# A change to a kernel

A Trainium2 kernel in raw Bass. Each change is traced through the code before it is run; then its result is given, and at the end why.

## The inputs

From the reference program:

~~~python
D_MODEL = 2048
BATCH = 1
SEQ = 256
DEPTH = 1
CHUNK = 64
H_A = 8
DK_A = 128
DV_A = 128
D_A = H_A * DK_A
H_B = 8
DH_B = 128
D_B = H_B * DH_B
N_PAST_CHUNKS = 8
BAND = N_PAST_CHUNKS + 1
REL_FUTURE = CHUNK - 1
REL_PAST = 2 * CHUNK - 1
N_REL = REL_FUTURE + REL_PAST + 1
D_FF = -(-8 * D_MODEL // (3 * 256)) * 256
N_IN = 4 * D_A + 3 * D_B + 2 * D_MODEL
EPS = 1e-6
N_MIXERS = 3
EXPAND = 2
D_INNER = EXPAND * D_MODEL
CHUNK_2 = 128
A_GROUPS = 8
A_GROUP_DIM = D_INNER // A_GROUPS
B_GROUPS = 8
B_GROUP_DIM = D_INNER // B_GROUPS
POOL_WINDOWS = (2, 4, 8, 16)
C_GROUPS = len(POOL_WINDOWS)
C_GROUP_DIM = D_INNER // C_GROUPS
_drawn_inputs = setup_inputs
def setup_inputs(seed=0):
    out = dict(first_inputs(seed))
    for name, value in second_inputs(seed + 1).items():
        if name != "x":
            out[name + "_2"] = value
    return out
def setup_inputs(seed=0):
    import zlib
    import numpy as np
    out = dict(_drawn_inputs(seed))
    spreads = {}
    factors = {'b_gate': 8.0,
     'norm_mix': 5.113,
     'norm_ffn': 15.246,
     'hgrn_lb_logits': 2.679,
     'hgrn_out_gain': 7.382,
     'q_gain': 8.0,
     'k_gain': 8.0,
     'rel_bias': 22.373,
     'a_v_gain_2': 59.624,
     'a_norm_2': 8.0,
     'a_b_s_2': 8.0}
    for name, (base, spread) in spreads.items():
        noise = np.random.default_rng([zlib.crc32(name.encode()), seed]).standard_normal(out[name].shape)
        drawn = base * np.exp(spread * noise) if base else spread * noise
        out[name] = __import__('jax').numpy.asarray(drawn.astype(out[name].dtype))
    for name, factor in factors.items():
        out[name] = (out[name] * factor).astype(out[name].dtype)
    return out
~~~

## The kernel

This version passes the check below. Parts that the changes do not touch are left out, as marked.

~~~python
from contextlib import ExitStack
import concourse.bass as bass
from concourse import mybir
ALU = mybir.AluOpType
ACT = mybir.ActivationFunctionType
F32 = mybir.dt.float32
F32R = mybir.dt.float32r
AX_X = mybir.AxisListType.X
P = 128
T = 256
TB = T // P
D = 2048
# ... lines 13 to 27 left out
NB = 512
UK = 2
RING = 4
LEVELS = 8
MASKED = 7
EXT = 384
MIXED = (2, 4, 6)
MIXED_FIRST = (4, 6)
MIXED_OUT = ((4, 8, 12, 16), (10, 14, 18))
# ... lines 37 to 42 stand in the diff
        self.first, self.stride = first, stride
        self.operand = operand
        self.pair = 2 * self.units
        assert self.pair % RING == 0
    def place(self, j):
        return (j // 2, j % 2) if self.form == "D" else (j % self.units, j // self.units)
class Chain:
    def __init__(self, eng, sem):
        self.eng, self.sem, self.base, self.step, self.at = eng, sem, 0, 0, 0
# ... lines 52 to 62 left out
def build(nc, x, w_in, b_gate, norm_mix, norm_ffn, lb_logits, out_gain, q_gain, k_gain, rel_bias,
# ... lines 64 to 66 left out
    with ctx:
# ... lines 68 to 79 left out
        raw = new("raw", [RING, UK, NB])
        w_hi = new("w_hi", [RING, UK, NB], F32R)
        w_lo = new("w_lo", [RING, UK, NB], F32R)
# ... lines 83 to 107 left out
        ax_two = at("ax_two", [UK, T], shared + 56 * KB)
# ... lines 109 to 116 left out
        a_two = at("a_two", [UK, T], shared + 56 * KB)
# ... lines 118 to 122 left out
        ff_hi = at("ff_hi", [PLACES, UK, T], a_at + 8 * KB, F32R)
        ff_lo = at("ff_lo", [PLACES, UK, T], a_at + 24 * KB, F32R)
# ... lines 125 to 127 left out
        y_hi = at("y_hi", [RING, UK, T], shared + 60 * KB, F32R)
        y_lo = at("y_lo", [RING, UK, T], shared + 68 * KB, F32R)
# ... lines 130 to 157 left out
        small = new("small", [64])
# ... lines 159 to 167 left out
        eps_c, gq_c = small[:, 0:1], small[:, 1:2]
        ssx, rx = small[:, 2:4], small[:, 4:6]
        mneg, psum_, rsum = small[:, 6:8], small[:, 8:10], small[:, 10:12]
        rv, rf = small[:, 12:14], small[:, 14:16]
        ssv = small[:, 16:32].rearrange("p (b g) -> p b g", b=TB)
        ssf = small[:, 32:40].rearrange("p (b g) -> p b g", b=TB)
        head_scale = small[:, 32:40]
        tot = small[:, 40:42]
        mpos = small[:, 42:44]
        ssx2 = small[:, 16:20].rearrange("p (b c) -> p b c", b=TB)
        r_tok = small[:, 44:46]
        head_sq = small[:, 16:16 + TB * H]
        r_x = at("r_x", [1, T], total_at)
        gp = ctx.enter_context(nc.psum_tensor("gp", [P, 2, 2, NB], F32))
        mx = ctx.enter_context(nc.psum_tensor("mx", [P, 4, NB], F32))
        turn_a, turn_b = mx[:, 2:4].rearrange("p a n -> p (a n)"), mx[:, 2:4].rearrange("p a (c t) -> p (a c) t", c=2)
        ext = nc.dram_tensor("ext", [H, EXT], F32, kind="Internal").ap()
        hankel = nc.dram_tensor("hankel", [H, P, T], F32, kind="Internal").ap()
        def sem(name):
            return ctx.enter_context(nc.semaphore(name))
# ... lines 188 to 193 stand in the diff
        op_ready = sem("op_ready")
        tile_turned = sem("tile_turned")
        tile_hi = sem("tile_hi")
        y_ready = sem("y_ready")
        scale_ready = sem("scale_ready")
        s_summed = sem("s_summed")
        s_hi_ready = sem("s_hi_ready")
# ... lines 201 to 211 left out
        z_done = sem("z_done")
# ... lines 213 to 296 left out
        S = [
            Segment(w_in, "T", 2, D, (0, NB), 2 * NB, a_op),
            Segment(w_in, "N", 1, D, (2 * DM, 2 * DM + NB), 2 * NB, a_op),
            Segment(w_in, "D", 1, D, (6 * DM, 6 * DM + NB), 2 * NB, a_op),
            Segment(w_in, "N", 1, D, (3 * DM, 3 * DM + NB), 2 * NB, a_op),
            Segment(w_in, "N", 2, D, (4 * DM, 4 * DM + NB), 2 * NB, a_op),
# ... lines 303 to 313 left out
        QF, IV, AV, G_IN, QK, GATES, PROJ_A, PROJ_B, OUT, FFN_IN, FFN_OUT, V_IN, UG_IN, Y_FIRST, Y_LAST = range(len(S))
        unit0, block0 = [0], [0]
        for s in S:
            unit0.append(unit0[-1] + s.steps * s.pair)
            block0.append(block0[-1] + s.steps * 2)
        OPS = {QF: DT, PROJ_A: H, PROJ_B: H, OUT: DT, FFN_IN: DT, V_IN: DT}
        ALONE = (QF, OUT, FFN_IN, V_IN)
# ... lines 321 to 325 left out
        TURN_M, TURN_H2, TURN_FF, TURN_H3, TURN_Y = 0, 4, 8, 8 + S[FFN_IN].steps, 12 + S[FFN_IN].steps
# ... lines 327 to 339 left out
        def mixed(k, i):
            if k == AV:
                return MIXED
            if k == FFN_OUT:
# ... lines 344 to 346 left out
            if isinstance(i, int) and i == 0 and k != UG_IN:
# ... lines 348 to 350 left out
        for k in (AV, FFN_IN, FFN_OUT, V_IN, UG_IN, Y_FIRST):
# ... lines 352 to 355 left out
        def pairs(k, i, n):
            if isinstance(i, int) and i == 0:
# ... lines 358 to 361 left out
        def tiles_ahead(k, i, j):
            ends_soon = isinstance(i, int) and i == S[k].steps - 1 and j >= S[k].pair - RING
            n = (j + RING) % S[k].pair
            if k == Y_LAST and not ends_soon:
                return Y_LAST, n % S[k].units * UK, j % RING
            if k == Y_FIRST and ends_soon:
                return Y_LAST, n * UK, j % RING
            if (k == Y_FIRST or k == UG_IN and ends_soon) and n % 2 == 0:
                return Y_FIRST, n // 2 * UK, n // 2 % PLACES
            if (k == FFN_OUT and not ends_soon or k == FFN_IN and ends_soon) and n % 2 == 0:
                return FFN_OUT, n // 2 * UK, place_of(i if k == FFN_OUT and j + RING == n else (i + 1) * (k == FFN_OUT), n // 2)
            return None
        def place_of(i, u):
# ... lines 375 to 380 stand in the diff
        block = ctx.enter_context(nc.Block())
        @block.sync
        def _(sp):
            def load_x(q):
                cols = slice(q * NB, (q + 1) * NB)
                for b in range(TB):
                    sp.dma_start(x_tok[:, b, cols], x[b * P:(b + 1) * P, cols]).then_inc(x_in[q], 16)
            load_x(0)
            def load(k, i):
                s = S[k]
                for j in range(s.pair):
                    if (k, i) == (0, 0) and j in (2, 4):
                        load_x(j // 2)
                        if j == 4:
# ... lines 395 to 400 stand in the diff
                    src = src.rearrange("(k p) n -> p k n", p=P)
                    if (k, i, j) == (0, 0, 0):
                        sp.dma_start(raw[:, 0, 0], src[:, 0]).then_inc(first_in, 16)
                        sp.dma_start(raw[:, 0, 1], src[:, 1]).then_inc(raw_in[0], 16)
                        continue
                    sp.dma_start(raw[:, j % RING], src).then_inc(raw_in[j % RING], 16)
            load(0, 0)
            with sp.Fori(1, S[0].steps) as i:
                load(0, i)
            for k in range(1, len(S)):
# ... lines 411 to 417 stand in the diff
                sp.wait_ge(rows, count)
                sp.dma_start(out[b * P:(b + 1) * P, cols], x_tok[:, b, cols]).then_inc(out_done, 16)
            sp.wait_ge(out_done, 16 * 5)
        @block.gpsimd
        def _(pool):
            own = Chain(pool, gp_self)
            own.link(pool.memset(ident[:], 0.0))
            pool.affine_select(out=ident[:], in_=ident[:], compare_op=ALU.not_equal, fill=1.0, base=0,
# ... lines 426 to 468 left out
            with pool.Fori(0, H // 2 - 1) as i:
# ... lines 470 to 479 left out
            pool.wait_ge(val_ready, 2)
            with pool.Fori(0, H) as h:
                pool.wait_ge(s_done, h + 1)
                pool.wait_ge(qk_copied, 8)
                pool.tensor_copy(q_head[:], g_a[:, 1, bass.ds(h, 1)].rearrange("p a t -> p (a t)")).then_inc(head_ready, 1)
                pool.wait_ge(exp_done, h + 1)
                pool.dma_start(hank[:], hankel[bass.ds(h, 1)].rearrange("a p t -> p (a t)")).then_inc(hank_in, 16)
# ... lines 487 to 492 stand in the diff
            with pool.Fori(0, G) as g:
                pool.wait_ge(sv_done, g + 1)
                pool.tensor_copy(v_one[:], v_g[:, bass.ds(g, 1)].rearrange("p a b n -> p (a b) n")).then_inc(v_one_in, 1)
            pool.wait_ge(unit_used, unit0[Y_FIRST])
            pool.dma_start(gain_fin[:, 0], final_norm.partition_broadcast(P)).then_inc(gain_in, 16)
# ... lines 498 to 507 stand in the diff
                        act.wait_ge(tile_hi, TURN_FF + (t + 1) // 4 + 1)
                    else:
                        act.wait_ge(y_ready, (t + 1) // 4 + 1)
                    act.activation(S[k].operand[0][:, place], (ff if k == FFN_OUT else y_all)[:, t:t + UK], ACT.Copy)
# ... lines 512 to 518 stand in the diff
                    if not (last and j >= s.pair - RING):
                        ahead(k, i, j)
                    if j % s.units == s.units - 1 and not (last and j == s.pair - 1):
                        b = j // s.units
                        act.wait_ge(unit_used, after(k, i, j + 1))
                        evac(i, b)
                    if mid is not None:
                        mid(i, j)
            def run(k, evac, per=0, final=False, mid=None, begin=0, end=None):
                steps = (S[k].steps if end is None else end) - final
                if steps - begin == 1:
                    step(k, begin, evac, mid=mid)
                else:
                    with act.Fori(begin, steps) as i:
# ... lines 533 to 541 left out
            act.activation(small[:, 62:63], eps_c, ACT.Copy)
            act.wait_ge(vec_ready, 1)
            def x_hi(g):
                act.wait_ge(turned, g + 1)
                for m in (2 * g, 2 * g + 1):
                    ins = act.activation(a_hi[:, m], mx[:, g % 4, (m % 2) * T:(m % 2 + 1) * T], ACT.Copy, scale=col(GAIN_MIX + m))
# ... lines 548 to 550 left out
            act.activation(w_hi[:, 0, 0], raw[:, 0, 0], ACT.Copy).then_inc(first_hi, 1)
            act.wait_ge(raw_in[0], 16)
            act.activation(w_hi[:, 0, 1], raw[:, 0, 1], ACT.Copy).then_inc(hi_ready, 1)
            x_hi(1)
            split(1, 16, None)
            x_hi(2)
            x_hi(3)
            split(2, 16, None)
            split(3, 16, None)
            act.sem_inc(o_copied, 1)
            act.sem_inc(exp_done, 1)
            def rms(dst, src, dim):
                return act.activation(dst, src, ACT.Sqrt, scale=1.0 / dim, bias=eps_c[0:dst.shape[0]])
            def x_squares(c):
# ... lines 565 to 568 left out
                act.sem_inc(x_squared, 1)
# ... lines 570 to 581 left out
            def x_sums_hi(i, j):
                if j in X_SUMS:
                    n = X_SUMS.index(j)
                    act.wait_ge(sx_summed, n + 1)
                    act.activation(sx_hi[:, n], sx_sum[:], ACT.Copy).then_inc(sx_hi_ready, 1)
            run(QF, none, mid=x_root, end=1)
# ... lines 588 to 606 left out
            def double_ahead(k, i, j):
                u, half = (j + RING) // 2, j % 2
                if u in mixed(k, i) and half == 1:
                    n = mixed(k, i).index(u)
# ... lines 611 to 614 left out
                    act.activation(t_of(k)[1][:], t_of(k)[0][:], ACT.Copy).then_inc(t_hi_ready, 1)
                    if k in (FFN_OUT, Y_FIRST):
                        act.wait_ge(sf_summed, sums_made(k, i, n))
                        act.activation(sf_hi[:], sf_sum[:], ACT.Copy).then_inc(sf_hi_ready, 1)
                else:
                    ahead(k, i, j)
            def parts(k, i):
                act.wait_ge(unit_used, after(k, i, last_unit(k, i) + 1))
# ... lines 623 to 625 left out
                act.activation(c_of(k)[:, 1], mx[:, 1], ACT.Copy).then_inc(parts_copied, 1)
# ... lines 627 to 640 left out
            def second_out(i, half):
# ... lines 642 to 644 left out
                act.sem_inc(val_ready, 1)
                if half == 1:
                    act.sem_inc(parts_read, 1)
# ... lines 648 to 651 left out
            def cross_copy(h):
                act.wait_ge(prod_done, h * 3 + 4)
                act.wait_ge(pv_done, h + 1)
                act.activation(p_t[:, P:2 * P], mx[:, 3, 0:P], ACT.Copy).then_inc(cross_copied, 1)
            def out_copy(h):
                act.wait_ge(pv_done, h + 2)
                act.activation(q_a[:, h], mx[:, 3, T:2 * T], ACT.Copy).then_inc(o_copied, 1)
# ... lines 659 to 675 left out
            def qk_copy(n, r):
                act.wait_ge(qk_turned, 2 * n + r + 1)
                h0 = 4 * (n % 2) + 2 * r
                act.activation(g_a[:, 1 + n // 2, h0:h0 + 2].rearrange("p a t -> p (a t)"), mx[:, 2], ACT.Copy,
                               scale=(gq_c, vec[:, 1, K_GAIN:K_GAIN + 1])[n // 2]).then_inc(qk_copied, 1)
# ... lines 681 to 730 left out
            def attention(i, j):
# ... lines 732 to 737 left out
                if u == 2:
                    act.wait_ge(pt_done, h + 1)
                    act.activation(p_t[:], mx[:, 1, 0:3 * P], ACT.Copy).then_inc(pt_copied, 1)
                if u == 3:
                    act.wait_ge(pv_done, h + (H + 2))
                    act.activation(g_a[:, 1, bass.ds(h, 1)].rearrange("p a t -> p (a t)"), mx[:, 3, T:2 * T], ACT.Copy).then_inc(o_copied, 1)
# ... lines 744 to 748 left out
            act.wait_ge(unit_used, unit0[PROJ_A])
            act.wait_ge(o_copied, 2 * H + 1)
            for c in range(2):
                act.activation(a_hi[:, 4 * c:4 * c + 4], q_b[:, 4 * c:4 * c + 4], ACT.Copy).then_inc(op_hi, 4)
# ... lines 753 to 758 left out
            def merged_hi(n):
                act.wait_ge(tile_turned, TURN_M + n + 1)
                act.activation(m_hi[:, 4 * n:4 * n + 4], turn_b, ACT.Copy).then_inc(tile_hi, 1)
# ... lines 762 to 773 left out
            def squares(n):
# ... lines 775 to 778 left out
                if n == 3:
                    act.sem_inc(sq_ready, 1)
            def stat_hi(n, turn, gain):
# ... lines 782 to 784 left out
                if n:
                    act.wait_ge(op_ready, op0[FFN_IN if turn == TURN_H2 else V_IN] + 4 * n)
# ... lines 787 to 789 left out
            def mixed_hi(n, turn):
                act.wait_ge(s_summed, n + (3 if turn == TURN_H3 else 0))
                act.activation(s_hi[:, n - 1], s_sum[:], ACT.Copy).then_inc(s_hi_ready, 1)
            def residual(k, turn, gain):
# ... lines 794 to 796 left out
                def mid(i, j):
                    units = S[k].units
                    n = 2 * i + j // units - 1
                    if k == OUT and (i, j) == (0, 1):
                        merged_hi(3)
                    if j % units == 1 and n >= 0:
                        squares(n)
                    if j % units == 2 and n >= 0:
                        stat_hi(n, turn, gain)
                    if j % units == 5 and n >= 1:
                        mixed_hi(n, turn)
# ... lines 808 to 824 left out
            def ff_copy(i):
                act.wait_ge(tile_turned, i + (TURN_FF + 1))
                act.activation(ff[:, bass.ds(i * 4, 4)].rearrange("p a t -> p (a t)"), turn_a, ACT.Copy).then_inc(tile_hi, 1)
# ... lines 828 to 856 left out
            def fo_first(i, j):
                if j == 3:
                    ff_copy(S[FFN_IN].steps - 1)
            def fo_second(i, j):
                rows_hi(0, j - 1)
            double_step(FFN_OUT, 0, None, fo_first)
            double_step(FFN_OUT, 1, None, fo_second)
            def v_first(i, j):
# ... lines 865 to 870 left out
                if j == 2:
                    act.wait_ge(ws_turned, 1)
                    act.activation(ws_t[:, 1].rearrange("p g n -> p (g n)"), mx[:, 0:2].rearrange("p a n -> p (a n)"),
                                   ACT.Copy).then_inc(ws_copied, 1)
            def v_out(i, half):
                dst = [v_g[:, bass.ds(i * 2 + half, 1), t].rearrange("p a n -> p (a n)") for t in range(TB)]
                for t, c in enumerate(((0, 3), (2, 1))[half]):
                    own.link(act.activation(dst[t], c_part[:, c], ACT.Gelu_apprx_tanh, scale=r_tok[:, t:t + 1]))
                if half == 1:
                    act.sem_inc(parts_read, 1)
# ... lines 881 to 887 left out
            with act.Fori(1, S[V_IN].steps) as i:
# ... lines 889 to 891 left out
            act.sem_inc(sums, 1)
            def ug(i, half):
                for t, c in enumerate(((0, 3), (2, 1))[half]):
                    ins = act.activation(c_part[:, c], c_part[:, c], (ACT.Gelu_apprx_tanh, ACT.Silu)[half],
                                         scale=r_tok[:, t:t + 1])
                if half == 1:
                    ins.then_inc(ug_acted, 1)
            def sv_copy(g):
                act.wait_ge(sv_done, g + 2)
                if not isinstance(g, int) or g:
                    act.wait_ge(y_ready, g)
                for c in range(4):
                    ins = act.activation(y_one[:, c], mx[:, c // 2, (c % 2) * T:(c % 2 + 1) * T], ACT.Copy,
                                         scale=vec[:, 0, bass.ds(g * 4 + (V_GAIN + c), 1)])
                ins.then_inc(sv_copied, 1)
            def w_copy(g):
                act.wait_ge(tile_turned, g + (TURN_Y + 1))
                act.activation(w_turned.rearrange("p a t -> p (a t)"), turn_a, ACT.Copy).then_inc(tile_hi, 1)
# ... lines 910 to 920 left out
            with act.Fori(2, G - 1) as i:
# ... lines 922 to 935 left out
            def block_squares(n):
                fin_square(n, 0)
                own.link(fin_square(n, 1))
                act.sem_inc(fin_squared, 1)
# ... lines 940 to 945 left out
            for t in range(TB):
                own.link(fin_square(3, t))
                act.sem_inc(fin_squared, 1)
                act.wait_ge(sums2, 4 + t)
                rms(rf[:, t:t + 1], tot[:, t:t + 1], D).then_inc(rstd_ready, 1)
            act.wait_ge(scale_ready, 3)
            act.activation(x_tok[:, 1, LAST_A], x_tok[:, 1, LAST_A], ACT.Copy, scale=rf[:, 1:2]).then_inc(rows_a, 1)
# ... lines 953 to 960 stand in the diff
                    hi, lo = S[k].operand
                    dve.tensor_tensor(lo[:, place], src, hi[:, place].bitcast(F32), ALU.subtract)
                dve.tensor_tensor(w_lo[:, slot], raw[:, slot], w_hi[:, slot], ALU.subtract).then_inc(lo_ready, 1)
            def ends(k, i, j):
                return k == OUT and (i, j) == (S[k].steps - 1, S[k].pair - 1)
            def step(k, i, evac, last=False, mid=None):
                s = S[k]
                for j in range(s.pair):
                    if not (last and j >= s.pair - RING):
                        if ends(k, i, j):
                            dve.wait_ge(unit_used, after(k, i, j + 1))
                            evac(i, 1)
                        split(j % RING, after(k, i, RING + j + 1), tiles_ahead(k, i, j))
                    if j % s.units == s.units - 1 and not ends(k, i, j) and not (last and j == s.pair - 1):
                        b = j // s.units
                        dve.wait_ge(unit_used, after(k, i, j + 1))
# ... lines 977 to 979 left out
            def run(k, evac, per=0, final=False, mid=None, begin=0, end=None):
                steps = (S[k].steps if end is None else end) - final
                if steps - begin == 1:
                    step(k, begin, evac, mid=mid)
                else:
                    with dve.Fori(begin, steps) as i:
# ... lines 986 to 992 left out
            dve.memset(small[:, 0:1], EPS).then_inc(warm, 1)
            dve.memset(ones[:], 1.0).then_inc(warm, 1)
            dve.memset(gp[:, 0, 0, 0:1], 0.0).then_inc(bank_free[0], 1)
            dve.memset(gp[:, 1, 0, 0:1], 0.0).then_inc(bank_free[1], 1)
            dve.wait_ge(vec_t, 1)
            dve.tensor_copy(vec[:, 0, 0:DT], gp[:, 1, 0, 0:DT]).then_inc(vec_ready, 1)
# ... lines 999 to 1007 left out
            dve.tensor_tensor(w_lo[:, 0, 0], raw[:, 0, 0], w_hi[:, 0, 0], ALU.subtract).then_inc(first_lo, 1)
            dve.wait_ge(hi_ready, 1)
            dve.tensor_tensor(w_lo[:, 0, 1], raw[:, 0, 1], w_hi[:, 0, 1], ALU.subtract).then_inc(lo_ready, 1)
            x_lo(1)
            split(1, 2)
            x_lo(2)
            x_lo(3)
            split(2, 3)
            split(3, 4)
            dve.sem_inc(p_ready, 1)
            def scaled(dst, b, factors):
                dve.tensor_tensor(dst, gp[:, b].rearrange("p a (c t) -> p (a c) t", c=2), factors[:].broadcast_to([P, 4, T]),
                                  ALU.mult).then_inc(bank_free[b], 1)
            def channel_vectors():
# ... lines 1022 to 1026 left out
                dve.tensor_copy(vec[:, 0, DT:ROWS0], gp[:, 1, 0, DT:ROWS0])
                own.link(dve.tensor_copy(vec[:, 1, 0:ROWS1], gp[:, 1, 1, 0:ROWS1]))
                own.link(dve.tensor_scalar(gq_c, vec[:, 1, Q_GAIN:Q_GAIN + 1], DH ** -0.5, None, ALU.mult))
                dve.sem_inc(vec_ready, 1)
# ... lines 1031 to 1034 left out
            def bounds():
                dve.wait_ge(lb_exp, 1)
                own.link(dve.tensor_tensor(lbw[:, 0], lbw[:, 2], lbw[:, 3], ALU.add))
                own.link(dve.reciprocal(lbw[:, 1], lbw[:, 0]))
                own.link(dve.tensor_tensor(lbw[:, 4], lbw[:, 2], lbw[:, 1], ALU.mult))
                own.link(dve.tensor_scalar(lbw[:, 5], lbw[:, 4], -1.0, 1.0, ALU.mult, ALU.add))
            def x_inverse_(i, j):
# ... lines 1042 to 1044 left out
                if j == 5:
                    dve.wait_ge(x_squared, 2)
                    dve.tensor_reduce(ssx, ssx2, AX_X, ALU.add).then_inc(x_summed, 1)
# ... lines 1048 to 1051 left out
                if j == 6:
# ... lines 1053 to 1057 left out
                    own.link(dve.tensor_scalar(mneg, mneg, -0.5, 1.5, ALU.mult, ALU.add))
# ... lines 1059 to 1071 left out
            run(QF, qf_first, mid=x_inverse_, end=1)
            def x_sums(i, j):
                if j in X_SUMS:
                    n = X_SUMS.index(j)
                    two = slice(UK * MIXED[n], UK * MIXED[n] + UK)
                    own.link(dve.tensor_tensor(ax_two[:], a_hi[:, two].bitcast(F32), a_lo[:, two].bitcast(F32), ALU.add))
                    a11, a21, a12, a22 = ax_two[:, 0, 0:P], ax_two[:, 0, P:T], ax_two[:, 1, 0:P], ax_two[:, 1, P:T]
                    own.link(dve.tensor_tensor(sx_sum[:, 0], a21, a22, ALU.add))
# ... lines 1080 to 1082 left out
                    dve.sem_inc(sx_summed, 1)
                if j - 1 in X_SUMS:
                    n = X_SUMS.index(j - 1)
                    dve.wait_ge(sx_hi_ready, n + 1)
                    own.link(dve.tensor_tensor(sx_lo[:, n], sx_sum[:], sx_hi[:, n].bitcast(F32), ALU.subtract))
                    dve.sem_inc(sx_ready, 1)
            run(QF, qf_out, mid=x_sums, begin=1)
            def decays(h, buf, part_):
# ... lines 1091 to 1103 left out
                if part_ == 1:
# ... lines 1105 to 1107 left out
                    dve.tensor_scalar(z[:, c3:T], scan[:, c3:T], scan[:, c3 - 1:c3], None, ALU.add)
                    own.link(dve.tensor_scalar(z[:, 0:c1], scan[:, 0:c1], scan[:, c1 - 1:c1], -1.0, ALU.subtract, ALU.mult))
                    dve.tensor_scalar(z[:, 0:c1], z[:, 0:c1], scan[:, c2 - 1:c2], None, ALU.add).then_inc(z_ready, 1)
            def sums_within(h):
                lf = f_a[:, bass.ds(h, 1)].rearrange("p a t -> p (a t)")
                for c in range(T // CHUNK):
                    c0, c1 = c * CHUNK, (c + 1) * CHUNK
                    ins = dve.tensor_tensor_scan(scan[:, c0:c1], ones[:, 0:CHUNK], lf[:, c0:c1], 0.0, ALU.mult, ALU.add)
                own.link(ins)
            def scores(h, b):
# ... lines 1118 to 1123 left out
                own.link(dve.tensor_reduce(dst, masked[:].rearrange("p l t -> p t l"), AX_X, ALU.add))
                dve.tensor_tensor(dst[0:CHUNK, CHUNK:P], dst[0:CHUNK, CHUNK:P],
                                  part8[0:CHUNK, MASKED * P:MASKED * P + CHUNK], ALU.add).then_inc(p_ready, 1)
            def weight_sums(k, i, n, j):
                slots = (j % RING, (j + 1) % RING)
                for q, slot in enumerate(slots):
                    use = (unit0[k] + RING + j + q) // RING + 1
                    dve.wait_ge(raw_in[slot], i * (16 * S[k].pair // RING) + 16 * use)
                if not (isinstance(i, int) and pairs(k, i, n) == 0):
                    dve.wait_ge(t_lo_ready, pairs(k, i, n))
                if k in (FFN_OUT, Y_FIRST):
                    if k == FFN_OUT:
# ... lines 1136 to 1138 left out
                    t = mixed(k, i)[n] * UK
                    f = ff if k == FFN_OUT else y_all
                    a11, a21, a12, a22 = f[:, t, 0:P], f[:, t, P:T], f[:, t + 1, 0:P], f[:, t + 1, P:T]
                    own.link(dve.tensor_tensor(sf_sum[:, 0], a21, a22, ALU.add))
                    dve.tensor_tensor(sf_sum[:, 2], a11, a21, ALU.subtract)
                    own.link(dve.tensor_tensor(sf_sum[:, 1], sf_sum[:, 0], a11, ALU.subtract))
                    dve.tensor_tensor(sf_sum[:, 3], a12, sf_sum[:, 1], ALU.subtract).then_inc(sf_summed, 1)
                (b11, b21), (b12, b22) = [[raw[:, slot, kk] for kk in range(UK)] for slot in slots]
                own.link(dve.tensor_tensor(t_of(k)[0][:, 0], b22, b12, ALU.subtract))
                dve.tensor_tensor(b12, b12, b11, ALU.subtract)
                own.link(dve.tensor_tensor(t_of(k)[0][:, 1], b11, t_of(k)[0][:, 0], ALU.add))
                dve.tensor_tensor(t_of(k)[0][:, 2], b21, t_of(k)[0][:, 1], ALU.subtract).then_inc(t_summed, 1)
            def double_ahead(k, i, j):
# ... lines 1152 to 1158 stand in the diff
                    if k in (FFN_OUT, Y_FIRST):
                        dve.wait_ge(sf_hi_ready, sums_made(k, i, mixed(k, i).index(u)))
                        dve.tensor_tensor(sf_lo[:], sf_sum[:], sf_hi[:].bitcast(F32), ALU.subtract).then_inc(sf_ready, 1)
            def parts(k, i):
                dve.wait_ge(parts_copied, dbl(k, i) + 1)
                dve.wait_ge(t_used, pairs(k, i, len(mixed(k, i))))
                own.link(dve.tensor_tensor(c_of(k)[:, 2], mx[:, 2], c_of(k)[:, 0], ALU.add))
                own.link(dve.tensor_tensor(c_of(k)[:, 3], mx[:, 3], c_of(k)[:, 2], ALU.add))
                own.link(dve.tensor_tensor(c_of(k)[:, 2], c_of(k)[:, 2], c_of(k)[:, 1], ALU.add))
                dve.tensor_tensor(c_of(k)[:, 1], c_of(k)[:, 3], c_of(k)[:, 1], ALU.add).then_inc(parts_added, 1)
            def whole(k, i, half):
                for m in range(TB):
                    if m == 0:
                        dve.wait_ge(z_done, 2 * dbl(k, i) + (half + 1))
                    else:
                        dve.wait_ge(unit_used, after(k, i, S[k].pair - 1 + half))
# ... lines 1175 to 1177 left out
                    ins = dve.tensor_tensor(c_of(k)[:, c], gp[:, half, m], c_of(k)[:, c], ALU.add)
                ins.then_inc(bank_free[half], 1)
            def rows_with_parts(k, i):
                for half in range(2):
                    for m in range(TB):
                        dve.wait_ge(parts_added, dbl(k, i) + 1)
                        xn = x_tok[:, m, (2 * i + half) * NB:(2 * i + half + 1) * NB]
                        ins = dve.tensor_tensor(xn, c_part[:, ((0, 2), (3, 1))[m][half]], xn, ALU.add)
                own.link(ins)
                dve.sem_inc(parts_read, 1)
            def rows_whole(k, i, half):
                for m in range(TB):
                    if m == 0:
                        dve.wait_ge(z_done, 2 * dbl(k, i) + (half + 1))
                    else:
                        dve.wait_ge(unit_used, after(k, i, S[k].pair - 1 + half))
                    xn = x_tok[:, m, (2 * i + half) * NB:(2 * i + half + 1) * NB]
                    ins = dve.tensor_tensor(xn, gp[:, half, m], xn, ALU.add)
                    if k == Y_FIRST:
                        own.link(ins)
                        dve.sem_inc(evac_v, 1)
                if k == Y_FIRST:
                    dve.sem_inc(bank_free[half], 1)
                else:
                    ins.then_inc(bank_free[half], 1)
            def double_step(k, i, head, mid):
                for j in range(S[k].pair):
                    if j == 0 and not (isinstance(i, int) and i == 0):
                        head(i - 1)
                    if j == last_unit(k, i):
                        parts(k, i)
                        if k in (FFN_OUT, Y_FIRST):
                            rows_with_parts(k, i)
                    sooner = k == FFN_IN and isinstance(i, int) and i == S[k].steps - 1
                    if j in (S[k].pair - 3, S[k].pair - 1 - sooner):
                        half = 0 if j == S[k].pair - 3 else 1
                        if k in (FFN_OUT, Y_FIRST):
# ... lines 1215 to 1219 left out
            def double_loop(k, begin, end, head, mid):
                with dve.Fori(begin, end) as i:
                    own.enter(i - begin, 2 * len(MIXED) + 3)
                    double_step(k, i, head, mid)
                    own.leave(end - begin)
            def no_mid(i, j):
                pass
            def hgrn_first(i, j):
                if j == 1:
                    dve.wait_ge(sig_ready, 2)
                    for h in range(H):
                        ins = dve.tensor_scalar(f_a[:, h], f_a[:, h], lbw[:, 5, h:h + 1], lbw[:, 4, h:h + 1], ALU.mult, ALU.add)
                    own.link(ins)
                if j == 2:
                    own.link(dve.tensor_scalar(keys[:], f_a, -1.0, 1.0, ALU.mult, ALU.add))
# ... lines 1235 to 1258 left out
            def qk_sums(i, b):
                dve.wait_ge(qk_squared, 2 * i + b + 1)
                dve.tensor_reduce(head_scale, by_head(qk_tok[:]), AX_X, ALU.add).then_inc(qk_summed, 1)
# ... lines 1262 to 1282 left out
            def norms(i, j):
                if j == 1:
                    dve.wait_ge(sq_ready, 1)
                    dve.tensor_reduce(head_sq, wide[:].rearrange("p a (t d) -> p (a t) d", d=DH), AX_X, ALU.add).then_inc(ms_done, 1)
# ... lines 1287 to 1334 left out
            def proj_a(i, b):
                ga = gate_block(i, b)
                dve.tensor_tensor(ga, gp[:, b], ga, ALU.mult).then_inc(bank_free[b], 1)
            def proj_b(i, b):
                ga, gb = gate_block(i, b), gate_block(i + 2, b)
                own.link(dve.tensor_tensor(gb, gp[:, b], gb, ALU.mult))
                dve.sem_inc(bank_free[b], 1)
                own.link(dve.tensor_tensor(ga, ga, gb, ALU.add))
                dve.sem_inc(evac_v, 1)
# ... lines 1344 to 1373 left out
            def residual(k, turn, gain):
# ... lines 1375 to 1380 left out
                def mid(i, j):
                    units = S[k].units
                    n = 2 * i + j // units - 1
                    if k == OUT and (i, j) == (0, 2):
                        merged_lo(3)
                    if j % units == 3 and n >= 0:
                        stat_lo(n, turn, gain)
                    if j % units == 6 and n >= 1:
                        mixed_lo(n, turn)
                return evac, mid
            def mean_square(r):
                dve.wait_ge(sq_ready, 2 + r)
                own.link(dve.tensor_reduce(tot, ssf, AX_X, ALU.add))
                dve.sem_inc(sums2, 1)
# ... lines 1395 to 1411 left out
            def product(i):
                dve.wait_ge(silu_made, i + 1)
                dve.wait_ge(tile_turned, i + TURN_FF)
                dve.wait_ge(bank_free[1], freed(FFN_IN, i + 1))
# ... lines 1416 to 1450 left out
            def ug_first(i, j):
                if j == 3:
                    dve.wait_ge(sums, 1)
                    own.link(dve.tensor_reduce(tot, ssv, AX_X, ALU.add))
                    dve.sem_inc(sums2, 1)
# ... lines 1456 to 1485 left out
            def fin(i, b):
                for t in range(TB):
                    xf = x_tok[:, t, (2 + b) * NB:(3 + b) * NB]
                    own.link(dve.tensor_tensor(xf, gp[:, b, t], xf, ALU.add))
                    dve.sem_inc(evac_v, 1)
                dve.sem_inc(bank_free[b], 1)
# ... lines 1492 to 1510 left out
            def last_sum(t):
                xf = x_tok[:, t, LAST_N]
                own.link(dve.tensor_tensor(xf, gp[:, 1, t], xf, ALU.add))
                dve.sem_inc(evac_v, 1)
# ... lines 1515 to 1517 left out
                dve.sem_inc(sums2, 1)
# ... lines 1519 to 1527 left out
            dve.wait_ge(unit_used, after(Y_LAST, 0, S[Y_LAST].pair))
            last_sum(1)
            dve.sem_inc(scale_ready, 1)
# ... lines 1531 to 1533 left out
        def _(pe):
            def unit(k, i, j, rows=None):
                s = S[k]
                hi, lo = s.operand
                b, u, slot = j // s.units, j % s.units, j % RING
                first_unit = isinstance(i, int) and (k, i, j) == (0, 0, 0)
                pe.wait_ge(first_lo if first_unit else lo_ready, after(k, i, j + 1))
                for kk in range(UK):
                    if first_unit and kk == 1:
                        pe.wait_ge(lo_ready, 1)
                    t = u * UK + kk
                    first = u == 0 and kk == 0
                    last = u == s.units - 1 and kk == UK - 1
                    for m in range(4 if s.form == "T" else 2) if rows is None else rows:
                        for p, (wp, ap) in enumerate(((w_hi, hi), (w_hi, lo), (w_lo, hi))):
                            if s.form == "T":
                                out_ = gp[:, b, m // 2, (m % 2) * T:(m % 2 + 1) * T]
                                stat, mov = wp[:, slot, kk, m * P:(m + 1) * P], ap[:, t, :]
                                start = first and m % 2 == 0 and p == 0
                            else:
                                out_ = gp[:, b, m, :]
                                stat = ap[:, slot, kk, m * P:(m + 1) * P] if k == Y_LAST else ap[:, t, m * P:(m + 1) * P]
                                mov = wp[:, slot, kk, :]
                                start = first and p == 0
                            ins = pe.matmul(out_, stat, mov, start=start, stop=last and p == 2, skip_group_check=True)
                if rows != (0,):
                    ins.then_inc(unit_used, 1)
                elif j == s.pair - 1:
                    ins.then_inc(first_rows, 1)
            def step(k, i, mid, end=None):
                s = S[k]
                for j in range(s.pair if end is None else end):
                    if j % s.units == 0:
                        b = j // s.units
                        pe.wait_ge(bank_free[b], i + (block0[k] // 2 + 1))
                    if k in OPS:
                        pe.wait_ge(op_ready, op0[k] + (j % s.units + 1) * UK)
                    unit(k, i, j)
                    if mid is not None:
                        mid(i, j)
            def run(k, mid=None, begin=0, end=None):
                end = S[k].steps if end is None else end
                if end - begin == 1:
                    step(k, begin, mid)
                    return
                with pe.Fori(begin, end) as i:
                    step(k, i, mid)
            pe.wait_ge(warm, 2)
            def keep_warm(n):
                for _ in range(n):
                    pe.matmul(mx[:, 3, 0:P], ones[:], ones[:], start=True, stop=True, skip_group_check=True)
# ... lines 1585 to 1588 left out
            pe.transpose(gp[:, 1, 0, 0:DT], vec_rows[0:DT, 0], ident[0:DT, 0:DT]).then_inc(vec_t, 1)
# ... lines 1590 to 1599 left out
            def turn_vectors():
                pe.wait_ge(vec_in, 16 * 7)
                pe.wait_ge(vec_ready, 1)
                pe.transpose(gp[:, 1, 0, 0:ROWS0], vec_rows[0:ROWS0, 0], ident[0:ROWS0, 0:ROWS0])
                pe.transpose(gp[:, 1, 1, 0:ROWS1], vec_rows[0:ROWS1, 1], ident[0:ROWS1, 0:ROWS1]).then_inc(vec_t, 1)
            turn_in(0)
            keep_warm(8)
            for credit in (prod_done, pv_done, s_done, sv_done):
                pe.sem_inc(credit, 1)
            def three(out_, stat, mov, start, stop):
                for p, (sp_, mp) in enumerate(((0, 0), (1, 0), (0, 1))):
                    ins = pe.matmul(out_, stat[sp_], mov[mp], start=start and p == 0, stop=stop and p == 2,
                                    skip_group_check=True)
                return ins
            def operand(k, i, u, kk, m):
                if k == FFN_OUT:
                    return [x_[:, place_of(i, u), kk, m * P:(m + 1) * P] for x_ in (ff_hi, ff_lo)]
# ... lines 1617 to 1622 stand in the diff
                    slot = (2 * u + half) % RING
# ... lines 1624 to 1629 stand in the diff
                                        u == 0 and kk == 0, u == end and kk == UK - 1)
                        if u == end and m == 0:
                            ins.then_inc(z_done, 1)
                    ins.then_inc(unit_used, 1)
                    mid(i, 2 * u + half)
            def shared_banks(k, i):
                if isinstance(i, int) and i == 0:
                    if k == AV:
# ... lines 1638 to 1640 left out
                    elif k == FFN_OUT:
# ... lines 1642 to 1651 left out
                elif k == FFN_IN:
                    pe.wait_ge(tile_hi, i + TURN_FF)
                elif k == FFN_OUT:
# ... lines 1655 to 1660 left out
            def mixed_pair(k, i, u, mid):
                n = mixed(k, i).index(u)
                first, last = n == 0, n == len(mixed(k, i)) - 1
                s0, s1 = 2 * u % RING, (2 * u + 1) % RING
                a11, a12, a22 = [operand(k, i, u, kk, m) for kk, m in ((0, 0), (1, 0), (1, 1))]
                if k in (FFN_OUT, Y_FIRST):
                    s1_, s2_, s3_, s4_ = [[x_[:, q] for x_ in (sf_hi, sf_lo)] for q in range(4)]
                else:
                    s1_, s2_, s3_, s4_ = [[x_[:, MIXED.index(u), q] for x_ in ((sx_hi, sx_lo) if k == AV else (s_hi, s_lo))]
                                      for q in range(4)]
                wt = lambda slot, kk: [w_[:, slot, kk] for w_ in (w_hi, w_lo)]
# ... lines 1672 to 1674 left out
                pe.wait_ge(lo_ready, after(k, i, 2 * u + 1))
                three(mx[:, 0], a11, wt(s0, 0), first, last)
                three(gp[:, 0, 0], a12, wt(s0, 1), False, False).then_inc(unit_used, 1)
                mid(i, 2 * u)
                pe.wait_ge(lo_ready, after(k, i, 2 * u + 2))
                if k in (FFN_OUT, Y_FIRST):
                    pe.wait_ge(sf_ready, sums_made(k, i, n))
                three(mx[:, 1], s1_, wt(s1, 0), first, last)
                three(gp[:, 1, 0], s4_, wt(s1, 1), False, False).then_inc(unit_used, 1)
# ... lines 1684 to 1686 left out
                three(gp[:, 0, 1], a22, tt(2), False, False).then_inc(t_used, 1)
                mid(i, 2 * u + 1)
            def double_step(k, i, mid):
                for u in range(S[k].units):
                    if k in OPS:
                        pe.wait_ge(op_ready, op0[k] + (u + 1) * UK)
                    (mixed_pair if u in mixed(k, i) else plain_pair)(k, i, u, mid)
            def x_spread_(i, j):
# ... lines 1695 to 1700 left out
                if j == 9:
                    pe.wait_ge(x_inverse, 1)
                    pe.matmul(mx[:, 2, 0:T], ones[:], scan[:], start=True, stop=True, skip_group_check=True).then_inc(x_spread, 1)
                if j == 6:
                    pe.wait_ge(vec_ready, 2)
            run(QF, mid=x_spread_, end=1)
# ... lines 1707 to 1712 left out
            def level_products(h, b, buf):
# ... lines 1714 to 1718 left out
                pe.matmul(part8[:, 0:P], key_head[buf][:, tb], q_a[:, bass.ds(h, 1), tb].rearrange("p a t -> p (a t)"),
                          start=True, stop=True, skip_group_check=True)
                for l in range(MASKED - 1):
                    pe.matmul(part8[:, (l + 1) * P:(l + 2) * P], decay[buf][:, l, tb], decay[buf][:, l, tb],
                              start=True, stop=True, skip_group_check=True)
                c0 = b * P
                pe.matmul(part8[0:CHUNK, MASKED * P:MASKED * P + CHUNK], decay[buf][:, LEVELS - 2, c0:c0 + CHUNK],
                          decay[buf][:, LEVELS - 2, c0 + CHUNK:c0 + P], start=True, stop=True,
                          skip_group_check=True).then_inc(prod_done, 1)
            def values(h):
# ... lines 1729 to 1731 left out
                pe.matmul(mx[:, 3, T + P:2 * T], v_head[:, 1], p_t[:, T:3 * P], start=False, stop=True,
                          skip_group_check=True).then_inc(pv_done, 1)
            def values_by_token(h):
# ... lines 1735 to 1738 left out
                pe.matmul(mx[:, 3, T + P:2 * T], p_t[:, 2 * P:3 * P], v_head[:, 1], start=False, stop=True,
                          skip_group_check=True).then_inc(pv_done, 1)
# ... lines 1741 to 1744 left out
            def hgrn(i, j):
# ... lines 1746 to 1750 left out
                if u == 4:
                    level_products(h, 1, b)
                    pe.wait_ge(o_copied, h + 1)
                    pe.matmul(mx[:, 3, 0:P], decay[b][:, LEVELS - 1, 0:P], decay[b][:, LEVELS - 1, P:T], start=True,
                              stop=True, skip_group_check=True).then_inc(prod_done, 1)
# ... lines 1756 to 1786 left out
            def attention(i, j):
                h, u = (i - 2) * 4 + j // 4, j % 4
                if u == 0:
# ... lines 1790 to 1797 left out
                    pe.matmul(s_[:, P:3 * P], q_head[:, P:T], kh, start=True, stop=True,
                              skip_group_check=True).then_inc(s_done, 1)
# ... lines 1800 to 1836 left out
            def turn_ff(i):
                pe.wait_ge(parts_added, dbl(FFN_IN, i + 1))
                pe.wait_ge(parts_read, dbl(FFN_IN, i + 1))
# ... lines 1840 to 1934 left out
~~~

## The check

Each version is built for the chip and then run in the instruction-level simulator with its race detector on. The run must end, and the outputs must be finite and agree with the reference within bounds. A version can fail by a data race, a semaphore race, a deadlock, NaN or inf, wrong values, a read of memory that it has not written, or a refusal by the build. The simulator fills memory that was never written with NaN and refuses most reads of bytes that still belong to an earlier tile. The race detector takes semaphore waits and drains, with what follows from them, as order. Queue order serves between TensorE's matmuls and transposes, except in the row-tile case below; on another engine it does not order a compute instruction's write after an earlier compute instruction's read, whatever the distance. It also counts as data races, when nothing orders them, two engines on one PSUM bank and 32-partition quadrant, reads included; two matmuls from different row tiles of one tiling mode into one bank and quadrant; and two Pool instructions in which different Q7 cores both read or both write the same 16 partitions, the cores being counted from each operand's start partition. A wait on an engine's compute instruction covers its earlier compute instructions. Most reads of SBUF or PSUM bytes last written under another tensor's name are refused, padding included.

## Change 1, to the kernel above

~~~diff
--- before.py
+++ after.py
@@ -37,6 +37,7 @@
 MIXED_V = (6,)
 MIXED_Y = (4, 8, 12)
 PLACES = 3
+ADDED = (7, 11, 15)
 class Segment:
     def __init__(self, weights, form, steps, rows, first, stride, operand):
         self.w, self.form, self.steps, self.units = weights, form, steps, rows // (UK * P)
@@ -188,6 +189,8 @@
         raw_in = [sem(f"raw_in{s}") for s in range(RING)]
         hi_ready = sem("hi_ready")
         lo_ready = sem("lo_ready")
+        neg_ready = sem("neg_ready")
+        lo_added = [sem(f"lo_added{n}") for n in range(len(ADDED))]
         unit_used = sem("unit_used")
         bank_free = [sem(f"bank_free{i}") for i in range(2)]
         op_hi = sem("op_hi")
@@ -375,6 +378,8 @@
             return (i * S[FFN_OUT].units + u) % PLACES
         def sums_made(k, i, n):
             return (len(MIXED_OUT[0] + MIXED_OUT[1]) if k == Y_FIRST else (0, len(MIXED_OUT[0]))[i]) + n + 1
+        def added(k, unit):
+            return k == FFN_IN and unit in ADDED
         X_SUMS = (2, 6, 11)
         def after(k, i, units):
             return i * S[k].pair + (unit0[k] + units)
@@ -395,6 +400,12 @@
                             load_x(3)
                     if (k, i) != (0, 0) or j >= RING:
                         sp.wait_ge(lo_ready, after(k, i, j + 1 - RING))
+                    if added(k, j - RING):
+                        sp.wait_ge(lo_added[ADDED.index(j - RING)], i * 16 + 16)
+                    if k == FFN_IN and j == RING - 1 and not (isinstance(i, int) and i == 0):
+                        sp.wait_ge(lo_added[-1], i * 16)
+                    if (k, i, j) == (FFN_OUT, 0, RING - 1):
+                        sp.wait_ge(lo_added[-1], 16 * S[FFN_IN].steps)
                     u, half = s.place(j)
                     c = s.first[half]
                     src = s.w[u * UK * P:(u + 1) * UK * P, bass.ds(i * s.stride + c, NB)]
@@ -411,7 +422,9 @@
                 if S[k].steps == 1:
                     load(k, 0)
                     continue
-                with sp.Fori(0, S[k].steps) as i:
+                if k in (FFN_IN, FFN_OUT):
+                    load(k, 0)
+                with sp.Fori(1 if k in (FFN_IN, FFN_OUT) else 0, S[k].steps) as i:
                     load(k, i)
             for n, (b, rows, count, cols) in enumerate(((0, rows_v, 1, slice(0, D // 2)), (0, rows_v, 2, slice(D // 2, D)),
                                                         (1, rows_v, 3, LAST_V), (1, rows_a, 1, LAST_A), (1, rows_v, 4, LAST_N))):
@@ -487,6 +500,10 @@
                 head_values(h, 1)
             pool.wait_ge(op_ready, op0[FFN_IN] + DT)
             pool.dma_start(ws_raw[:], a_w_s.rearrange("g p q -> p g q")).then_inc(ws_in, 16)
+            with pool.Fori(0, S[FFN_IN].steps) as i:
+                for n, unit in enumerate(ADDED):
+                    pool.wait_ge(neg_ready, i * len(ADDED) + (n + 1))
+                    pool.dma_start(w_lo[:, unit % RING].bitcast(F32), raw[:, unit % RING], accum_op=ALU.add).then_inc(lo_added[n], 16)
             pool.wait_ge(ws_turned, 1)
             pool.dma_start(bs_all[:].rearrange("p g n -> p (g n)"), a_b_s.partition_broadcast(P)).then_inc(bs_in, 16)
             pool.wait_ge(sums, 1)
@@ -498,10 +515,12 @@
         @block.scalar
         def _(act):
             own = Chain(act, act_self)
-            def split(slot, use, used, tiles=None):
+            def split(slot, use, used, tiles=None, by_dma=False):
                 act.wait_ge(raw_in[slot], use)
                 if used is not None:
                     act.wait_ge(unit_used, used)
+                if by_dma:
+                    act.activation(w_lo[:, slot], raw[:, slot], ACT.Copy, scale=-1.0).then_inc(neg_ready, 1)
                 if tiles is not None:
                     k, t, place = tiles
                     if k == FFN_OUT:
@@ -512,7 +531,8 @@
                 act.activation(w_hi[:, slot], raw[:, slot], ACT.Copy).then_inc(hi_ready, 1)
             def ahead(k, i, j):
                 n = unit0[k] + RING + j
-                split(j % RING, i * (16 * S[k].pair // RING) + 16 * (n // RING + 1), after(k, i, j + 1), tiles_ahead(k, i, j))
+                split(j % RING, i * (16 * S[k].pair // RING) + 16 * (n // RING + 1), after(k, i, j + 1), tiles_ahead(k, i, j),
+                      added(k, j + RING))
             def step(k, i, evac, last=False, mid=None):
                 s = S[k]
                 for j in range(s.pair):
@@ -953,8 +973,11 @@
         @block.vector
         def _(dve):
             own = Chain(dve, dve_self)
-            def split(slot, n, tiles=None):
+            def split(slot, n, tiles=None, by_dma=False):
                 dve.wait_ge(hi_ready, n)
+                if by_dma:
+                    dve.sem_inc(lo_ready, 1)
+                    return
                 if tiles is not None:
                     k, t, place = tiles
                     src = (ff if k == FFN_OUT else y_all)[:, t:t + UK]
@@ -1152,7 +1175,7 @@
                 u, half = (j + RING) // 2, j % 2
                 if u in mixed(k, i) and half == 0:
                     weight_sums(k, i, mixed(k, i).index(u), j)
-                split(j % RING, after(k, i, RING + j + 1), tiles_ahead(k, i, j))
+                split(j % RING, after(k, i, RING + j + 1), tiles_ahead(k, i, j), added(k, j + RING))
                 if u in mixed(k, i) and half == 1:
                     dve.wait_ge(t_hi_ready, pairs(k, i, mixed(k, i).index(u) + 1))
                     dve.tensor_tensor(t_of(k)[2][:], t_of(k)[0][:], t_of(k)[1][:].bitcast(F32), ALU.subtract).then_inc(t_lo_ready, 1)
@@ -1617,6 +1640,22 @@
                 if k == Y_FIRST:
                     return [x_[:, u % PLACES, kk, m * P:(m + 1) * P] for x_ in (ff_hi, ff_lo)]
                 return [x_[:, UK * u + kk, m * P:(m + 1) * P] for x_ in (a_hi, a_lo)]
+            def added_unit(k, i, u, half):
+                slot = (2 * u + half) % RING
+                for m in range(TB):
+                    for kk in range(UK):
+                        for stat in operand(k, i, u, kk, m):
+                            pe.matmul(gp[:, half, m], stat, w_hi[:, slot, kk], start=False, stop=False, skip_group_check=True)
+            def added_low(k, i, u, half):
+                slot, end = (2 * u + half) % RING, S[k].units - 1
+                pe.wait_ge(lo_added[ADDED.index(2 * u + half)], i * 16 + 16)
+                for m in range(TB):
+                    for kk in range(UK):
+                        ins = pe.matmul(gp[:, half, m], operand(k, i, u, kk, m)[0], w_lo[:, slot, kk], start=False,
+                                        stop=u == end and kk == UK - 1, skip_group_check=True)
+                    if u == end and m == 0:
+                        ins.then_inc(z_done, 1)
+                return ins
             def plain_pair(k, i, u, mid):
                 end = S[k].units - 1
                 for half in range(2):
@@ -1624,6 +1663,12 @@
                     if u == 0:
                         pe.wait_ge(bank_free[half], freed(k, i))
                     pe.wait_ge(lo_ready, after(k, i, 2 * u + half + 1))
+                    if added(k, 2 * u + half):
+                        added_unit(k, i, u, half)
+                        ins = added_low(k, i, u, half)
+                        ins.then_inc(unit_used, 1)
+                        mid(i, 2 * u + half)
+                        continue
                     for m in range(TB):
                         for kk in range(UK):
                             ins = three(gp[:, half, m], operand(k, i, u, kk, m), [w_[:, slot, kk] for w_ in (w_hi, w_lo)],
~~~

### Trace

1. Hunks, in the diff's order.
- `ADDED = (7, 11, 15)`: unit indices within a step.
- New semaphores `neg_ready` and `lo_added[0..2]`.
- `added(k, unit)`: true only for FFN_IN at units 7, 11, 15.
- SP `load`: extra waits on `lo_added` before `raw` slots are refilled.
- SP loop: trip 0 of FFN_IN and FFN_OUT is peeled.
- Pool: a loop of accumulating DMAs `raw` → `w_lo` (viewed as F32), +16 on `lo_added[n]`.
- ACT `split`/`ahead`: writes `w_lo[:, slot]` as minus `raw`, +1 on `neg_ready`.
- DVE `split`/`double_ahead`: for these units no subtraction, only `dve.sem_inc(lo_ready, 1)`.
- PE: `added_unit` (two products), `added_low` (third product after `lo_added`), used in `plain_pair`.

2. Shapes. D = 2048 and UK·P = 256 give 8 units and a pair of 16. D_FF = 5632 gives 11 steps of 512. Units 7, 11, 15 are pairs u = 3, 5, 7, half 1, all in slot 3. `MIXED` is (2, 4, 6) and `MIXED_FIRST` (4, 6), so these u belong to `plain_pair`. Slots 0 and 1 serve the mixed pairs, so the in-place `raw` change in `weight_sums` does not reach slot 3.

3. Does ACT negate each unit exactly once per step? `added(k, j + RING)` is true at j = 3, 7, 11; j = 12..15 give 16..19, not in the tuple. Three increments per step: 1, 2, 3 at i = 0; 16, 17, 18 at i = 5; 31, 32, 33 at i = 10. Pool waits `i * len(ADDED) + (n + 1)`, the same numbers.

4. May ACT overwrite `w_lo` slot 3? For unit 7 (j = 3) it waits `after(k, i, 4)`, so unit 3 has been used by PE, and PE had waited for DVE's write through `lo_ready`. For unit 11 it waits on unit 7, whose `unit_used` sits behind `added_low`'s wait on `lo_added[0]`. Both earlier readers and writers are ordered.

5. DMA values and legality. The ACT output has dtype F32R and the same rounding as `w_hi`, with the sign turned; adding `raw` leaves `raw - w_hi`. The transfer is F32 to F32 after `.bitcast(F32)`, so it is not a cast. The Trainium skill's DMA page allows accumulation only from GpSimd, which is the issuer. ACT's write is ordered by `neg_ready`, and `raw`'s arrival by ACT's wait on `raw_in`. Whether the builder objects to an F32 writer of an operand read as F32R, the Trainium skill does not say; no verdict rests on that.

6. `raw` slot 3 refill. At j = 11 and 15 SP waits `lo_added[0]` and `[1]` for i*16+16: 16 at i = 0, 96 at i = 5, 176 at i = 10. Unit 15 is covered at the next step's j = 3 by `lo_added[-1]` ≥ i*16, and after step 10 by FFN_OUT's wait for 176. The peeled trip makes `(k, i, j) == (FFN_OUT, 0, RING - 1)` a real comparison. The full count of each DMA is waited for before its semaphore's next use, because the next negation needs a later `raw` load.

7. PE. `added_unit` issues hi·hi and lo·hi, and `added_low` issues hi·lo: the three terms of `three`. None is u = 0, so `start=False` is right. At unit 15, `z_done` is placed on m = 0, kk = 1 and `unit_used` on the last matmul of m = 1. `z_done` still grows once per half.

8. Can Pool's preceding wait `op0[FFN_IN] + DT` close a cycle with unit 7? ACT could be held at j = 7 by unit 7. The last four operand tiles must then come from mids before that point. The lines that place FFN_IN's first-step mids are left out; the residual pattern puts those that make operand tiles at j = 2, 3, 5 and 6, before ACT needs unit 7. No cycle can be shown.

9. Dropped DVE work: does the early return skip a tile copy? `tiles_ahead` for FFN_IN is non-None only with `ends_soon`, j ≥ 12; the added units come at j = 3, 7, 11. Nothing is skipped.

10. `lo_ready` is a counter with which PE distinguishes units: unit 6 waits `after(k, i, 7)` and unit 7 waits `after(k, i, 8)`. At j = 2 DVE issues `dve.tensor_tensor(w_lo[:, slot], ...).then_inc(lo_ready, 1)` for unit 6, slot 2, whose increment comes at completion. At j = 3 it runs `dve.wait_ge(hi_ready, n)` and then `dve.sem_inc(lo_ready, 1)`. Is the second increment held until the first has happened?

11. `hi_ready` for unit 7 comes from ACT after `raw_in[3]` and `unit_used` for unit 3. Neither depends on DVE finishing unit 6. No `own.link` stands between the two in the printed lines, and u = 3 calls no `weight_sums`. The Trainium skill's PSUM page says a sequencer-only semaphore operation waits for earlier instructions to be dispatched, not completed. Elsewhere this kernel puts `own.link` before such increments, as in `own.link(dve.tensor_reduce(tot, ssf, AX_X, ALU.add))` then `dve.sem_inc(sums2, 1)`.

12. With c = `after(k, i, 6)`, the counter stands at c when unit 5 is done. PE waits for c + 1 before reading `w_lo` slot 2. The bare increment for unit 7 can supply c + 1 while unit 6's subtraction is still writing. So two different increments can meet one wait, and the read of `w_lo` slot 2 would lose its order too. The same holds at j = 7 after unit 10 and at j = 11 after unit 14, on every step.

13. Would timing hide it? ACT runs two activations over 1024 elements for unit 7, so unit 6's subtraction usually ends first and the values may come out right. A detector that goes by order does not depend on that. The check's rule that a wait on an engine's instruction covers earlier ones would save it only if the bare increment counts as an engine instruction; the linked form elsewhere suggests otherwise.

14. Weighing. The `raw` and `w_lo` hand-overs, counts and PE terms hold. The one open order is the bare `lo_ready` increment mixed with completion increments on the same semaphore. It is met first at unit 7 of FFN_IN's step 0, as a wait that either increment can satisfy. The forecast is a semaphore race, with a pass possible if that increment is treated as following DVE's earlier work.

Verdict before the run: it fails with a semaphore race (chance of passing: 42 in 100).

### Result

The version failed with a semaphore race.

~~~text
SemaphoreRace: DVE (I-6310) increments semaphore 105:lo_ready from 251 to 252 and is not ordered after SP (I-881)'s wait for it >= 251, which can be met by DVE (I-6308) (incremented it to 251) and also by this update: on hardware the wait may pass after either.
~~~

## Trying a fix

Steps 10 to 12 found this: I-6310 is the bare `dve.sem_inc(lo_ready, 1)`, and I-6308 is likely the preceding subtraction's increment to 251. Either can satisfy SP's wait for 251. The bare increment needs the preceding completion; waiting in `split` serves all three added units.

~~~diff
--- before.py
+++ after.py
@@ -977,4 +977,5 @@
                 dve.wait_ge(hi_ready, n)
                 if by_dma:
+                    dve.wait_ge(lo_ready, n - 1)
                     dve.sem_inc(lo_ready, 1)
                     return
~~~

For an added unit `n` is the count after its own increment, so `n - 1` is reached only when the previous subtraction has completed. The bare increment is then ordered after every increment that SP's or PE's wait counted. DVE issued those increments earlier, so no cycle arises. The counts stay as they were. What remains is that the accumulating DMA or its `lo_added` waits, not yet fully judged, may hold a second fault. Chance of passing: 82 in 100.

The patched version passed the check.

The patched version passed, which confirms that ordering the bare increment after the previous one cures the fault, and that no second fault followed in the check; it was not run on a chip. The patch keeps the whole change. `likely` in the cause was right to stand: the message does not name the lines behind its ids.

## Why change 1 failed

The rule is the check's: an increment that a `wait_ge` does not count, but that could meet it in place of a counted one, must be ordered after that wait or after the increments which that wait counted. In the printed lines of the kernel before the change, every `lo_ready` increment was on a subtraction. A chip could be harmed: SP could overwrite `raw` slot 2 while it is read, or PE could read an unfinished `w_lo`; neither was run.

The trace in hindsight. The forecast was right. Steps 10 to 12 decided it; they followed PE's wait, while the message names SP's wait on the same value, likely the one at j = 14 before slot 2 is refilled. One claim fails: step 14's "met first at unit 7 of FFN_IN's step 0". The message's step from 251 to 252 fits unit 11 (240 + 12); unit 7 would need a base of 244, no multiple of 8, though the earlier segments come in steps of 16 or 8 units. Step 12's claim that the race holds at unit 7 too, on every step, is therefore not shown for step 0: FFN_IN's mids, which could link the two increments there, are left out. The result settles step 13's doubt: the bare increment does not count as following DVE's earlier work. Step 5's doubt about the F32 writer is settled as well, since the build accepted it. Step 8 rested on left-out mids and a guess at their pattern. Step 2's 11 steps rest on a segment line left out. The pass of the patched version bears out the hand-overs and counts of steps 3 to 7 in the check.

To carry over. When a change replaces an engine instruction that raised a shared counter with a bare `sem_inc`, check, for every engine that waits on that counter, the loader included, that the bare increment is ordered after the completion increments which the wait counts, or after the wait itself.
